# A change to a kernel

A Trainium2 kernel in Tile. Each change is traced through the code before it is run; then its result is given, and at the end why.

## The inputs

From the reference program:

~~~python
D_MODEL = 1024
BATCH = 1
SEQ = 512
DEPTH = 1
D_BRANCH = 512
N_BRANCHES = 3
EPS = 1e-6
GMLP_CHUNK = 128
GMLP_GROUPS = 4
GMLP_GDIM = D_BRANCH // GMLP_GROUPS
GLA_HEADS = 4
GLA_DK = D_BRANCH // 2 // GLA_HEADS
GLA_DV = D_BRANCH // GLA_HEADS
GLA_GATE_RANK = 16
GLA_GATE_TAU = 16.0
GLA_CHUNK = 64
DSA_HEADS = 4
DSA_HDIM = D_BRANCH // DSA_HEADS
DSA_IDX_HEADS = 4
DSA_IDX_DIM = 64
DSA_QBLOCK = 128
DSA_TOPK_MAX = 256
N_BUCKETS = 32
MAX_DISTANCE = 128
N_GROUPS = 4
EXPERTS_PER_GROUP = 4
N_EXPERTS = N_GROUPS * EXPERTS_PER_GROUP
D_EXPERT = 256
TOPK_IN_GROUP = 2
IN_SIZES = (
    D_BRANCH, D_BRANCH,
    GLA_HEADS * GLA_DK, GLA_HEADS * GLA_DK,
    GLA_HEADS * GLA_DV, GLA_HEADS * GLA_DV,
    GLA_GATE_RANK,
    DSA_HEADS * DSA_HDIM, DSA_HEADS * DSA_HDIM, DSA_HEADS * DSA_HDIM,
    DSA_IDX_HEADS * DSA_IDX_DIM, DSA_IDX_DIM, DSA_IDX_HEADS,
    N_BRANCHES * D_MODEL,
)
N_IN = sum(IN_SIZES)
kernel_name = "hybrid_gmlp_gla_dsa_hier_moe"
~~~

The reference program's inputs, by name, type and shape:

~~~text
x: float32 [1, 512, 1024]
c: float32 [1, 1024]
w_mod: float32 [1, 1024, 6144]
b_mod: float32 [1, 6144]
g_norm1: float32 [1, 1024]
g_norm2: float32 [1, 1024]
w_in: float32 [1, 1024, 7508]
gmlp_ln_g: float32 [1, 512]
gmlp_ln_b: float32 [1, 512]
gmlp_w_s: float32 [1, 4, 128, 128]
gmlp_b_s: float32 [1, 4, 128]
gla_w_gate2: float32 [1, 16, 256]
gla_b_gate: float32 [1, 256]
gla_norm_g: float32 [1, 128]
dsa_qnorm_g: float32 [1, 128]
dsa_knorm_g: float32 [1, 128]
rel_bias: float32 [32, 4]
w_branch: float32 [1, 3, 512, 1024]
b_branch_gate: float32 [1, 3, 1024]
w_out: float32 [1, 1024, 1024]
w_group: float32 [1, 1024, 4]
b_group: float32 [1, 4]
w_router: float32 [1, 1024, 16]
b_router: float32 [1, 16]
w_exp_gate: float32 [1, 16, 1024, 256]
w_exp_up: float32 [1, 16, 1024, 256]
w_exp_down: float32 [1, 16, 256, 1024]
~~~

## The kernel

This version passes the check below. Parts that the changes do not touch are left out, as marked.

~~~python
import math
from contextlib import ExitStack
from types import SimpleNamespace
import numpy as np
import concourse.bass as bass
import concourse.tile as tile
from concourse import mybir
from concourse.bass import ds
from concourse._compat import with_exitstack
FT = mybir.dt.float32
FR = mybir.dt.float32r
I32 = mybir.dt.int32
AF = mybir.ActivationFunctionType
OP = mybir.AluOpType
# ... lines 15 to 31 left out
PRE = 4
# ... lines 33 to 84 left out
def lay_out(a):
# ... lines 86 to 100 left out
    gs = []
# ... lines 102 to 142 left out
        for _, n, g in due:
# ... lines 144 to 151 left out
def trunk(ctx: ExitStack, tc: tile.TileContext, I, out, dbg=None):
# ... lines 153 to 157 left out
    V, A, G, T, SY = nc.vector, nc.scalar, nc.gpsimd, nc.tensor, nc.sync
    consts = ctx.enter_context(tc.tile_pool(name="consts", bufs=1))
    dram = ctx.enter_context(tc.tile_pool(name="dram", bufs=1, space=DRAM))
# ... lines 161 to 164 left out
    def pool(name, st=ph1, bufs=1, side="left"):
        return st.enter_context(tc.tile_pool(name=name, bufs=bufs, side=side, reuse_waits="tile"))
# ... lines 167 to 176 left out
    BUFS = {"Y": 2, "YB": 2, "MG": 2, "T1": 1, "T2": 1, "T3": 1, "E": 2}
    def bank(name="ms"):
        return (pmm if name == "mm" else pms).tile([128, 512], FT, name="bank_" + name)
    def sml(name="s"):
        return sp_.tile([128, 512], FT, name=name, tag="s")
    def big(tag, name, dt=FT, n=2048):
        return {"Y": mp, "YB": mp, "T1": bp, "T2": bp}.get(tag, bt_).tile([128, n], dt, name=name, tag=tag, bufs=BUFS[tag])
# ... lines 184 to 192 left out
    def split(hi, lo, src, eng=None, scale=None):
# ... lines 194 to 199 left out
    ident = consts.tile([128, 128], FT, name="ident")
# ... lines 201 to 204 left out
    ones_c = consts.tile([128, 128], FR, name="ones_c")
# ... lines 206 to 235 left out
        {"V": V, "G": G}[eng].tensor_tensor(fu[i][1], first_raw[i], fu[i][0].bitcast(FT), OP.subtract)
# ... lines 237 to 302 left out
        {"V": V, "G": G}[eng].tensor_tensor(hT[1][:, dc], hf_.pop(dc), hT[0][:, dc].bitcast(FT), OP.subtract)
# ... lines 304 to 315 left out
        for _ in range(n):
# ... lines 317 to 348 left out
    mod_d = dram.tile([2, 1024], FT, name="mod_d")
    wv = Weave()
    R = SimpleNamespace()
# ... lines 352 to 354 left out
        for _ in range(min(n, len(bg))):
# ... lines 356 to 429 left out
    def indexer():
# ... lines 431 to 442 left out
        for h in range(4):
            a, b = (lo_, hi_) if h % 2 == 0 else (hi_, lo_)
            A.activation(iq[a, h], sb[1 + h // 2][a, :], AF.Copy)
# ... lines 446 to 448 left out
        for i in range(2):
            A.activation(gqk_t[:, 0, i], sb[3 + i], AF.Copy, scale=0.125)
# ... lines 451 to 454 left out
        for ti in range(NT):
            T.transpose(iwb[:, 4 * ti:4 * ti + 4], iwT[32:36, ti * 128:(ti + 1) * 128], ident[32:36, 32:36])
# ... lines 457 to 459 left out
        lst = []
        for ti in (1, 2, 3):
            wd = 128 * (ti + 1)
            sc = c1.tile([128, wd], FT, name=f"sc{ti}")
            sc_t.append(sc)
# ... lines 465 to 479 left out
            def rnd(sc=sc, r=0):
                m8 = sm.tile([128, 8], FT, name="m8", bufs=4)
# ... lines 482 to 485 left out
            for r in range(TOPK // 8):
                lst.append((r, ti, rnd))
        for r, _, f in sorted(lst, key=lambda a: (a[0], a[1])):
            bg.append(lambda f=f, r=r: f(r=r))
# ... lines 490 to 493 left out
        A.activation(us[0:4, :], ub[0:4, :], AF.Copy)
        uz = sm.tile([4, 128], FT, name="uz", bufs=1)
        G.memset(uz, 0.0)
        SY.dma_start(u_d[:, 0:512], us[0:4, :])
        SY.dma_start(u_d[:, 512:640], uz)
        SY.dma_start(m_d, bass.AP(tensor=u_d.tensor, offset=u_d.offset, ap=[[0, 128], [640, 4], [1, 640]]))
    gqk_t = big("T1", "gqkT").rearrange("p (a h t) -> p a h t", a=2, h=2)
    st = {}
    def gate_decay(gaug):
        ghl = big("E", "ghl", FR).rearrange("p (a t c) -> p a t c", a=2, t=4)
        st["ghl"] = ghl
        ms = []
        for j in range(2):
# ... lines 507 to 510 left out
            a, m = sml("ga"), sml("gm")
            A.activation(a, b, AF.Abs)
            V.tensor_scalar(m, b, 0.0, None, OP.min)
            ms.append((a, m))
        for a, m in ms:
            A.activation(a, a, AF.Exp, scale=-1.0)
        for a, m in ms:
            A.activation(a, a, AF.Ln, bias=1.0)
        for j, (a, m) in enumerate(ms):
            G.tensor_tensor(m, m, a, OP.subtract)
            split(ghl[:, 0, 2 * j:2 * j + 2].rearrange("p t c -> p (t c)"),
                  ghl[:, 1, 2 * j:2 * j + 2].rearrange("p t c -> p (t c)"), m, scale=1.0 / 16)
        dump("ghl", ghl.bitcast(FT))
        yield None
    def gla():
        ghl, gv, sg, yb = st["ghl"], st["gv"], st["sg"], st["yb"]
        P = c1.tile([128, 2, 256], FT, name="P")
# ... lines 528 to 531 left out
        G.memset(P, 0.0)
        t4 = lambda a: a.rearrange("p (t c) -> p t c", t=4)
        def pairs(AD, E, lv):
            B = LV[lv]
            b = bank()
            for ti in range(NT):
                c = slice(ti * 128, (ti + 1) * 128)
                T.matmul(b[:, c], E[:, c], P[:, :, ti * 64:(ti + 1) * 64], start=True, stop=True)
            b4 = b.rearrange("p (t h c) -> p t h c", t=4, h=2)
            for h in range(2):
                if lv >= 5:
                    for s0 in range(0, 128, 2 * B):
                        A.activation(t4(AD[h])[s0:s0 + B, :, s0 + B:s0 + 2 * B], b4[s0:s0 + B, :, h, s0 // 2:s0 // 2 + B], AF.Copy)
                else:
                    f = lambda a: a.rearrange("p t (n u b) -> p t n u b", u=2, b=B)[:, :, :, 1]
                    V.copy_predicated(f(t4(AD[h])), f(masks[lv + 1][:, None, :].to_broadcast([128, 4, 128])),
                                      b4[:, :, h].rearrange("p t (n b) -> p t n b", b=B))
        def diagonal(AD, pr):
# ... lines 550 to 552 left out
            for h in range(2):
                V.tensor_tensor(t4(AD[h]), ident[:, None, :].to_broadcast([128, 4, 128]),
                                b[:, h:8:2][:, :, None].to_broadcast([128, 4, 128]), OP.mult)
# ... lines 556 to 558 left out
        def scale_q(E, lv, half):
# ... lines 560 to 564 left out
            else:
                for h in range(2):
                    p_ = slice(64 * h, 64 * h + 64)
                    V.tensor_tensor(P[p_, h].rearrange("p (n b) -> p n b", b=B), odd(E[p_]), odd(q[p_]), OP.mult)
# ... lines 569 to 577 left out
        def finish(half, AD, AO1, AO2):
            yts = []
            for q in range(2):
# ... lines 581 to 603 left out
                yts.append(yt)
                yield 1
            yield 1
            for q in range(2):
                b = bank()
                for ti in range(NT):
                    T.transpose(b[:, ti * 128:(ti + 1) * 128], yts[q][:, ti * 128:(ti + 1) * 128], ident)
                split(yb[0][:, 2 * half + q], yb[1][:, 2 * half + q], b)
                yield 1
        for half in range(2):
# ... lines 614 to 619 left out
            for grp in range(2):
                E = big("E", "E").rearrange("p (l t) -> p l t", l=4)
# ... lines 622 to 633 left out
                for l in range(4):
# ... lines 635 to 641 left out
                    else:
                        for q in range(2):
# ... lines 644 to 648 left out
                            A.activation(AO2[q], b[:, 0:256], AF.Copy)
# ... lines 650 to 653 left out
            for ti, terms in enumerate((((0, suf), (1, one)), ((1, suf),), ((2, pre),), ((3, pre), (2, one)))):
                n = len(terms)
                for i, (tj, m) in enumerate(terms):
                    for k in range(2):
                        T.matmul(b[:, ti * 128:(ti + 1) * 128], ghl[:, k, tj, hc], m,
# ... lines 659 to 663 left out
            for q in range(2):
# ... lines 665 to 669 left out
                A.activation(AO1[q], b, AF.Copy)
# ... lines 671 to 675 left out
    def gmlp_ln():
        av = st["av"]
        lnv = [sml("lnv") for _ in range(3)]
        st["lnv"] = lnv
        for i in range(3):
            SY.dma_start(lnv[i], bcast(I["lnv"], 512, off=512 * i))
# ... lines 682 to 684 left out
        SY.dma_start(w4, I["w_s"].rearrange("g t s -> t g s"))
# ... lines 686 to 688 left out
        mv = sm.tile([128, 4, 2], FT, name="bmv", bufs=1)
        rv = sm.tile([128, 4], FT, name="lrs", bufs=1)
# ... lines 691 to 702 left out
        for g in range(4):
            T.transpose(b[:, g * 128:(g + 1) * 128], wsr[:, g * 128:(g + 1) * 128], ident)
        A.activation(wsT, b, AF.Copy)
    def gmlp_mix():
# ... lines 707 to 710 left out
        for g in range(4):
# ... lines 712 to 716 left out
            V.tensor_tensor(t.rearrange("p (t c) -> p t c", t=4), b.rearrange("p (t c) -> p t c", t=4),
                            lnv[2][:, None, g * 128:(g + 1) * 128].to_broadcast([128, 4, 128]), OP.add)
# ... lines 719 to 727 left out
    job_t("gk1", ev_gk1, lambda: (lambda t: (t[:, 0:1024], t[:, 1024:2048]))(big("T3", "gk_hl", FR)))
    def f():
        st["av"] = big("YB", "av").rearrange("p (t c) -> p t c", t=4)
        st["au"] = big("YB", "au").rearrange("p (t c) -> p t c", t=4)
    job_f(f)
    def av_hl(q):
        if q == 0:
            st["av_hl"] = [big("Y", "av_hl", FR) for _ in range(2)]
        return [t[:, 1024 * q:1024 * q + 1024] for t in st["av_hl"]]
    for i in range(2):
        def ev(b, j, i=i):
            A.activation(st["av"][:, 2 * j:2 * j + 2, i * 256:(i + 1) * 256], b, AF.Copy)
        job_m(f"av{i}", ev, None if i else av_hl)
    job_f(lambda: wv.start(gmlp_ln()))
    for g in range(4):
        def ev(b, g=g):
            A.activation(st["au"][:, g], b, AF.Copy)
# ... lines 745 to 747 left out
    def f():
        st["gv"] = big("T2", "gv").rearrange("p (t c) -> p t c", t=4)
        st["sg"] = big("T3", "sg").rearrange("p (t c) -> p t c", t=4)
        st["yb"] = pair("YB", "yb")
        V.tensor_scalar(gnb, gnb, 0.5, None, OP.mult)
    for i in range(2):
        def ev(b, j, i=i):
            A.activation(st["gv"][:, 2 * j:2 * j + 2, i * 256:(i + 1) * 256], b, AF.Copy)
# ... lines 756 to 759 left out
    for i in range(2):
        def ev(b, j, i=i):
            t = sml("gth").rearrange("p (t c) -> p t c", t=2)
            A.activation(t, b, AF.Tanh, scale=0.5)
            V.scalar_tensor_tensor(t, t, 1.0, b, OP.add, OP.mult)
            for q in range(2):
                G.tensor_tensor(st["sg"][:, 2 * j:2 * j + 2, i * 256 + q * 128:i * 256 + q * 128 + 128],
                                t[:, :, q * 128:(q + 1) * 128], gnb[:, None, :].to_broadcast([128, 2, 128]), OP.mult)
        job_m(f"gr{i}", ev)
    def job_up(n, i):
        us = add_units([("w", I["w_branch"][n].rearrange("(k p) d -> p k d", p=128)[:, :, i * 256:i * 256 + 256], 4)])
        def run():
            y = st["y" + "abc"[n]]
            for q in range(2):
# ... lines 774 to 785 left out
                else:
# ... lines 787 to 790 left out
                    else:
                        V.tensor_tensor(u, m, u, OP.add)
                        split(st["mgs"][0][dt // 4][:, dt % 4], st["mgs"][1][dt // 4][:, dt % 4], u, scale=0.5)
        jobs.append(run)
    def branch(n):
        for i in range(4):
            for q in range(2):
                dt = 2 * i + q
                def ev(b, dt=dt):
                    t = sml("gate")
                    A.activation(t, b, AF.Tanh, scale=0.5, bias=bgh[:, 8 * n + dt:8 * n + dt + 1])
# ... lines 802 to 806 left out
    def f():
        st["mg"] = [big("MG", "mg").rearrange("p (k t) -> p k t", k=4) for _ in range(2)]
    job_f(f)
    branch(0)
    def f():
        st["qT"] = big("Y", "qT").rearrange("p (h t) -> p h t", h=4)
        st["kT"] = big("Y", "kT").rearrange("p (h t) -> p h t", h=4)
    job_f(f)
    def qk_norm(qr, nm, i, j):
# ... lines 816 to 822 left out
        V.tensor_reduce(s4, sq.rearrange("p (a c) -> p a c", a=4), AX.X, OP.add)
        rsqrt(r4, s4, 1.0 / 128, 4)
        V.tensor_tensor(qr4, qr4, r4[:, :, None].to_broadcast([128, 4, 128]), OP.mult)
        yield 2
        pt = bank()
        for a in range(4):
            T.transpose(pt[:, a * 128:(a + 1) * 128], qr4[:, a], ident)
        o = dst[:, 2 * i:2 * i + 2, 256 * j:256 * j + 256].rearrange("p h (t x) -> p t h x", t=2)
        pi = pt.rearrange("p (t h x) -> p t h x", t=2, h=2)
        if nm == "dq":
            A.activation(o, pi, AF.Copy, scale=gqk)
        else:
            A.activation(o, pi, AF.Copy)
    def mod_unit(hf, kt, q):
        def fn(raw):
            if (kt, q) == (0, 0):
                st["acc", hf] = big("E", "acc")
            st["accn", hf] = st.get(("accn", hf), 0) + 1
            acc = st["acc", hf]
# ... lines 842 to 847 left out
    def mod_rows(hf):
        while st.get(("accn", hf), 0) < 16:
            yield 1
        acc = st["acc", hf]
        o = st["mod", hf] = big("T3" if hf else "E", "modb")
        hl = []
        def halves(j):
# ... lines 855 to 857 left out
            h = [sp_.tile([128, 512], FR, name="acc" + x, tag="s") for x in "hl"]
            A.activation(h[0], c, AF.Copy)
            G.tensor_tensor(h[1], c, h[0].bitcast(FT), OP.subtract)
            hl.append(h)
# ... lines 862 to 864 left out
        for j in range(4):
            s = slice(j * 512, (j + 1) * 512)
            halves(j + 2)
            gain = hf == 1 and j < 2
            bm = acc[:, s] if gain else o[:, s]
            A.dma_start(bm, bcast(I["b_mod"], 512, off=2048 * (hf + 1) + j * 512))
# ... lines 871 to 873 left out
            for i in range(2):
                T.matmul(b, ones_c, hl[j][i], start=i == 0, stop=i == 1)
            yield 1
            V.tensor_tensor(bm, b, bm, OP.add)
            if gain:
                V.scalar_tensor_tensor(o[:, s], bm, 1.0, o[:, s], OP.add, OP.mult)
            if hf == (j < 2):
                A.dma_start(mod_d[1 - hf:2 - hf, 512 * (j % 2):512 * (j % 2) + 512], (o[:, s] if gain else bm)[0:1])
            yield 1
# ... lines 883 to 890 stand in the diff
        V.tensor_copy(R.tok, tk[:, :, None].to_broadcast([128, 4, 4]))
        for i in (0, 3):
            G.tensor_copy(R.tw[:, :, :, i], tk[:, None, :].to_broadcast([128, 16, 4]))
            G.tensor_copy(R.twx[:, :, i], tk)
        G.tensor_copy(R.PC[:, :, 9], R.cst[:, C_IOTA:C_IOTA + 20])
        G.memset(R.PC[:, 16:20, 5:9], 0.0)
        t = sml("shw")[:, 0:216].rearrange("p (k n) -> p k n", k=8)
        V.tensor_tensor(t, R.wrs, R.mcol[:, 1, :, None].to_broadcast([128, 8, 27]), OP.mult)
        V.tensor_tensor(R.wrs, R.wrs, R.mcol[:, 0, :, None].to_broadcast([128, 8, 27]), OP.mult)
        t2 = sml("shr")
        V.tensor_reduce(t2[:, 0:27], t.rearrange("p k n -> p n k"), AX.X, OP.add)
        yield 2
        b = bank()
        T.matmul(b[:, 0:27], ones_c.bitcast(FT), t2[:, 0:27], start=True, stop=True)
        yield 1
        V.tensor_tensor(R.brb, R.brb, b[:, 0:27], OP.add)
    mods = [(hf, kt, q) for hf in (1, 0) for kt in range(8) for q in range(2)]
    def some_mods(n):
        for _ in range(min(n, len(mods))):
            m = mods.pop(0)
            job_a(*m, mod_unit(*m))
    for nm in ("dq", "dk"):
        for i in range(2):
            def ev(b, j, i=i, nm=nm):
                qr = sml("qr")
                A.activation(qr, b.rearrange("p t c -> p (t c)"), AF.Copy)
                wv.start(qk_norm(qr, nm, i, j), 1)
            job_m(f"{nm}{i}", ev)
            if (nm, i) == ("dk", 0):
                def f():
                    while not st.get("gla_done"):
                        wv.tick()
                    st["dv"] = big("T3", "dv").rearrange("p (t c) -> p t c", t=4)
# ... lines 924 to 926 left out
    for i in range(2):
        def ev(b, j, i=i):
            A.activation(st["dv"][:, 2 * j:2 * j + 2, i * 256:(i + 1) * 256], b, AF.Copy)
        job_m(f"dv{i}", ev)
        some_mods(MODS[2])
    def attend(h, ti):
        wd = 128 * (ti + 1)
        qT, kT, dv = st["qT"], st["kT"], st["dv"]
        if ti == 0:
            bt = sml("bt")
            SY.dma_start(bt, bass.AP(tensor=m_d.tensor, offset=m_d.offset + h * 640 + 127, ap=[[4 * 640 - 1, 128], [1, 512]]))
# ... lines 938 to 945 left out
        mx, nm, z, rz = [sm.tile([128, 1], FT, name=n, bufs=3) for n in ("mx", "nmx", "z", "rz")]
# ... lines 947 to 949 left out
        A.activation(L[:, 0:wd], L[:, 0:wd], AF.Exp, bias=nm, accum_out=z)
# ... lines 951 to 954 left out
        for si in range(ti + 1):
            T.transpose(pt[:, si * 128:(si + 1) * 128], L[:, si * 128:(si + 1) * 128], ident)
        pT = sml("pT")
        A.activation(pT[:, 0:wd], pt[:, 0:wd], AF.Copy)
# ... lines 959 to 970 left out
    def f():
        fill(len(bg))
        st["yc"] = [big(t, "yc", FR).rearrange("p (k t) -> p k t", k=4) for t in ("T1", "T2")]
# ... lines 974 to 979 left out
    for i in range(4):
        for q in range(2):
            dt = 2 * i + q
            def ev(b, dt=dt):
                t = sml("gate")
                A.activation(t, b, AF.Tanh, scale=0.5, bias=bgh[:, 8 + dt:8 + dt + 1])
                st["gate", 1, dt] = t
            job_t(f"ga{8 + dt}", ev)
            some_mods(MODS[3])
# ... lines 989 to 995 stand in the diff
    def expert_src(e, i):
        nm, k = (("w_eg", 8), ("w_eu", 8), ("w_ed", 2))[i]
        src = I[nm][e] if isinstance(e, int) else I[nm][ds(e, 1)].rearrange("e k f -> (e k) f")
        return src.rearrange("(p k) f -> p (k f)", k=k)
    SEQ = [(0, 0), (0, 1)]
    for e in range(16):
# ... lines 1002 to 1013 stand in the diff
            if e not in ids:
                v = R.ex_i if e == EX else R.perm[:, e - PRE:e - PRE + 1]
                ids[e] = nc.sync.value_load(v[0:1], min_val=0, max_val=15)
            e = ids[e]
        if j >= NRAW:
            raws[j] = raws[j - NRAW]
            if j % 2 == 0:
                duo[j] = duo[j - NRAW]
        elif j % 2:
            raws[j] = raws[j - 1, 1]
# ... lines 1024 to 1030 stand in the diff
        if eng is SY and HOLD_FROM <= j < HOLD_TO:
            SY.value_load(raws[j - AHEAD][0:1, 0:1].bitcast(I32))
        eng.dma_start(raws[j], expert_src(e, i % 2 if i < 4 else 2)[:, hf * 1024:hf * 1024 + 1024])
    def load_x():
        st["x1"] = [big(t, "x1").rearrange("p (t c) -> p t c", t=2) for t in ("T1", "T2")]
        for j in range(2):
            SY.dma_start(st["x1"][j], I["x"][256 * j:256 * j + 256].rearrange("(t p) d -> p t d", p=128))
    def f():
        while not st.get("att_done"):
            wv.tick()
        st["mgs"] = [[big(t, "mgs", FR).rearrange("p (k t) -> p k t", k=4) for t in r] for r in (("Y", "Y"), ("YB", "YB"))]
# ... lines 1042 to 1045 left out
    branch(2)
    def f():
        for i in range(2):
            dump(f"mg{i}", st["mg"][i])
        hps.close()
        rp = pool("rp", ctx, side="right")
# ... lines 1052 to 1058 stand in the diff
        G.memset(R.EL, OFF)
        G.memset(R.MT, OFF)
        A.dma_start(R.wrs, I["wr"].rearrange("(k p) n -> p k n", p=128))
        A.dma_start(R.brb, bcast(I["br"], 27))
        A.dma_start(R.cst, I["cst"][:, 0:C_LST])
        wv.start(router_consts(), 1)
        R.rawx = pool("rawx", ctx, bufs=5, side="right")
        for j in range(4):
            load_raw(j)
    jobs.insert(len(jobs) - 1, f)
    h2_d = dram.tile([512, 1024], FT, name="h2_d")
    X1 = lambda t: st["x1"][t // 2][:, t % 2]
    xT, part = {}, [0] * 4
    def out_evac(t, c0, n, b):
# ... lines 1073 to 1075 left out
        V.tensor_tensor(X1(t)[:, c], X1(t)[:, c], u, OP.add)
        sq = sml("sq2")[:, 0:n]
        A.activation(sq, X1(t)[:, c], AF.Square, scale=1.0 / 32, accum_out=R.ssp[:, t, part[t]:part[t] + 1])
        part[t] += 1
    def x1_t(t, c0, n, eng=None):
        b = bank()
        for i in range(0, n, 128):
            T.transpose(b[:, i:i + 128], X1(t)[:, c0 + i:c0 + i + 128], ident)
        d = sml("x1T")
        if eng is None:
            A.activation(d[:, 0:n], b[:, 0:n], AF.Copy)
        else:
            eng.tensor_copy(d[:, 0:n], b[:, 0:n])
        for i in range(0, n, 128):
            xT[t, (c0 + i) // 128] = d[:, i:i + 128]
    def logits(t, ks, b=None):
        b = b or bank()
        for k in ks:
            T.matmul(b[:, 0:27], xT.pop((t, k)), R.wrs[:, k], start=k in (0, 4), stop=k in (3, 7))
        if 3 in ks:
            V.tensor_copy(R.LG[:, t], b[:, 0:27])
        return b
    def norm_pre(t):
        V.tensor_reduce(R.ssum[:, t:t + 1], R.ssp[:, t, 0:3], AX.X, OP.add)
    def norm2(t):
        s = R.sm2.tile([128, 1], FT, name="ms2")
        V.scalar_tensor_tensor(s, R.ssp[:, t, 3:4], EPS, R.ssum[:, t:t + 1], OP.add, OP.add)
        G.tensor_tensor(R.rs2[:, t:t + 1], s, mhalf[:, 0:1], OP.pow)
    def norm_lg(t, b):
        V.scalar_tensor_tensor(R.LG[:, t], R.LG[:, t], R.rs2[:, t:t + 1], R.brb, OP.mult, OP.add)
        V.scalar_tensor_tensor(R.LG[:, t], b[:, 0:27], R.rs2[:, t:t + 1], R.LG[:, t], OP.mult, OP.add)
    def h2_rows(t, hf):
        s = slice(hf * 512, hf * 512 + 512)
        h2 = sml("h2")
        V.scalar_tensor_tensor(h2, X1(t)[:, s], R.rs2[:, t:t + 1], st["mod", 1][:, s], OP.mult, OP.mult)
        V.tensor_tensor(h2, h2, st["mod", 0][:, 1024 + hf * 512:1536 + hf * 512], OP.add)
        SY.dma_start(h2_d[t * 128:(t + 1) * 128, s], h2)
# ... lines 1113 to 1136 stand in the diff
        ts = slice(t0, t0 + 2)
        pair_ = range(t0, t0 + 2)
        lg, el, m1, m2 = R.LG[:, ts], R.EL[:, ts], R.MT[:, 0, ts], R.MT[:, 1, ts]
        r = R.sm2.tile([128, 2, 11], FT, name="rt_g")
        for t in pair_:
            V.match_replace(r[:, t - t0], R.MT[:, 0, t], R.LG[:, t, 0:11], -OFF)
        ng = R.nmem[:, ts, 16:20]
        V.tensor_tensor(ng, r[:, :, 0:4], lg[:, :, 0:4], OP.is_equal)
        for t in pair_:
            V.scalar_tensor_tensor(R.EL[:, t, 0:16].rearrange("p (g e) -> p g e", g=4), ng[:, t - t0, :, None].to_broadcast([128, 4, 4]), NEG,
                                   R.LG[:, t, 11:27].rearrange("p (g e) -> p g e", g=4), OP.mult, OP.add)
        m8 = R.sm2.tile([128, 2, 8], FT, name="rt_8")
        for t in pair_:
            V.max(m8[:, t - t0], R.EL[:, t, 0:16])
        V.tensor_copy(m2[:, :, 0:2], m8[:, :, 0:2])
        r2 = R.sm2.tile([128, 2, 22], FT, name="rt_r")
        for t in pair_:
            V.match_replace(r2[:, t - t0], R.MT[:, 1, t], R.EL[:, t], -OFF)
        V.tensor_tensor(R.mem[:, ts, 16:20], r[:, :, 0:4], lg[:, :, 0:4], OP.not_equal)
        V.tensor_tensor(R.mem[:, ts, 0:16], r2[:, :, 0:16], el[:, :, 0:16], OP.not_equal)
        V.tensor_tensor(R.nmem[:, ts, 0:16], r2[:, :, 0:16], el[:, :, 0:16], OP.is_equal)
    def weights():
        e16, e4, z = R.e16, R.e4, R.z
        V.tensor_tensor(e16, R.EL[:, :, 0:16], R.MT[:, 1, :, 0:1].to_broadcast([128, 4, 16]), OP.subtract)
        V.tensor_tensor(e4, R.LG[:, :, 0:4], R.MT[:, 0, :, 0:1].to_broadcast([128, 4, 4]), OP.subtract)
        A.activation(e16, e16, AF.Exp)
        A.activation(e4, e4, AF.Exp)
        V.tensor_tensor(e16, e16, R.mem[:, :, 0:16].bitcast(FT), OP.mult)
        V.tensor_reduce(z[:, 0], e16, AX.X, OP.add)
        V.tensor_reduce(z[:, 1], e4, AX.X, OP.add)
        V.tensor_tensor(z[:, 0], z[:, 0], z[:, 1], OP.mult)
        V.reciprocal(z[:, 0], z[:, 0])
        V.tensor_tensor(R.PC[:, 0:16, 5:9].rearrange("p e t -> p t e"), e16, z[:, 0, :, None].to_broadcast([128, 4, 16]), OP.mult)
    def tile_chain(t):
        x1_t(t, 512, 512)
        norm_pre(t)
        norm2(t)
        out_rows(t)
        yield 2 if t < 2 else 1
        norm_lg(t, logits(t, range(4, 8)))
# ... lines 1177 to 1188 stand in the diff
    us_o = []
    for g in range(4):
        for q in range(2):
            u = ("w", I["w_out"].rearrange("(k p) n -> p k n", p=128)[:, 4 * q:4 * q + 4, g * 256:g * 256 + 256], 4)
            us_o += add_units([u])
    ob = {}
# ... lines 1195 to 1204 left out
    def f():
# ... lines 1206 to 1208 left out
        for t, g in seq:
            parts = {(0, 0): [[(0, k7)]], (1, 0): [[(1, k7), (0, (7,)), (1, (7,))]]}.get((t, g), [[(t, range(4))], [(t, range(4, 8))]] if g > 1 else [[(t, range(8))]])
# ... lines 1211 to 1215 left out
            for t_ in {(0, 0): (), (1, 0): (0, 1)}.get((t, g), (t,)):
# ... lines 1217 to 1223 left out
            if (t, g) == (3, 2):
                wv.start(last_half(), 1)
                route(0)
                gather(0)
            for j in {(3, 1): (2,), (0, 2): (3,), (1, 2): (4,), (0, 3): (5,), (1, 3): (6,), (2, 2): (7,)}.get((t, g), ()):
                load_raw(2 * j)
                load_raw(2 * j + 1)
    job_f(f)
    prefetch(1, 3)
    load_consts()
    prefetch(3, 5, 3)
    go_all()
    lb = logits(3, (4, 5))
# ... lines 1237 to 1243 stand in the diff
        return (0, 1) if w == 0 else (1,)
    def native_dn(w):
        return (0, 1) if w == 0 else ()
    def w_units(w):
        r = lambda i: raws[AT[w, i]].rearrange("p (k c) -> p k c", k=4) if i < 4 else raws[AT[w, i]]
        gu, dn = [], []
        wfull[w] = gu, dn
        nat = native(w)
        def gu_unit(q, i):
            hf = q // 2
            if hf in nat:
                if i == 0:
                    t = duo[AT[w, 2 * hf]].rearrange("p (i k c) -> p k i c", i=2, k=4)
                    gu.append([t[:, 2 * (q % 2):2 * (q % 2) + 2]])
                return
            if len(gu) == q:
                gu.append([gp.tile([128, 2, 512], FR, name="gu" + x) for x in "hl"])
            c = slice(i * 256, i * 256 + 256)
# ... lines 1262 to 1268 stand in the diff
                return
            if w == 15:
                dn.append([gp.tile([128, 2, 512], FR, name="gu" + x).rearrange("p k c -> p (k c)") for x in "hl"])
            else:
                dn.append([ep.tile([128, 1024], FR, name=f"dn{x}{q}", bufs=1) for x in "hl"])
            split(dn[q][0], dn[q][1], r(4 + q))
        return [lambda q=q, i=i: gu_unit(q, i) for q in range(4) for i in range(2)] + [lambda q=q: dn_unit(q) for q in range(2)]
    def used(e):
        w = wset(e)
        if e == EX:
# ... lines 1279 to 1285 stand in the diff
    oh_, X_, wsl_, idx_, XT_, act_, aT_, yb_ = {}, {}, {}, {}, {}, {}, {}, {}
    NE = 17
    GR0 = range(4)
    shared = lambda e: e in GR0 or e >= GL
    first = lambda e: not shared(e) or e in (0, GL)
    last = lambda e: not shared(e) or e in (GR0[-1], NE - 1)
    def one_hot(e):
        po = R.PC[:, 16, 0:4] if e == 0 else R.eb[:, 0:4] if e == EX else R.posx if e == EX + 1 else R.posL if e == GL else R.PP[:, wset(e) - PRE, 0:4]
        oh = sp_.tile([128, 512], FR, name="oh", tag="s").rearrange("p (t j) -> p t j", t=4)
        V.tensor_tensor(oh, R.cst[:, None, C_IOTA:C_IOTA + 128].to_broadcast([128, 4, 128]),
                        po[:, :, None].to_broadcast([128, 4, 128]), OP.is_equal)
        oh_[e] = oh
    def slot_rows(e, b=None):
        if b is None:
            b = bank()
            for ti in range(NT):
                T.matmul(b[:, 0:4], oh_[e][:, ti], R.tok[:, ti], start=ti == 0, stop=ti == 3)
        idx = idx_[e] = R.sm2.tile([128, 1], I32, name="idx", bufs=8)
        V.tensor_copy(idx, b[:, 0:1])
        if e:
            X = X_[e] = st["mod", 1][:, 0:1024] if e % 2 else ep.tile([128, 1024], FT, name="X", bufs=1)
            G.indirect_dma_start(X, None, h2_d, bass.IndirectOffsetOnAxis(idx[:, 0:1], 0))
    def slot_w(e):
# ... lines 1309 to 1312 left out
        wsl = R.sm2.tile([128, 2], FT, name="wsl", bufs=8)
# ... lines 1314 to 1317 left out
    def slots(e):
        if not shared(e):
            slot_rows(e, slot_w(e))
            return
        slot_rows(e)
        b, oh = bank(), oh_.pop(e)
        for ti in range(NT):
            T.matmul(b[:, 0:8], oh[:, ti], (R.twL if e else R.tw0)[:, ti], start=ti == 0, stop=ti == 3)
        w8 = R.sm2.tile([128, 4, 2], FT, name="w8", bufs=1)
        V.tensor_copy(w8, b[:, 0:8].rearrange("p (e i) -> p e i", e=4))
# ... lines 1328 to 1337 stand in the diff
        split(XT[0], XT[1], XT_[0][0][0])
        for e in GR0[1:]:
            XT_[e] = [XT, XT_[0][1]]
    def x_rows(e):
        if e in GR0:
            return
        if e > GL:
            XT_[e] = XT_[GL]
            return
        X = X_.pop(e)
        XT_[e] = []
        for hf in range(2):
            nat = hf in native(wset(e))
            XT = [ep.tile([128, 4, 128], FT, name="XTf", bufs=2)] if nat else [ep.tile([128, 4, 128], FR, name="XT" + x, bufs=2) for x in "hl"]
            b = bank()
            for k in range(4):
                T.transpose(b[:, k * 128:(k + 1) * 128], X[:, 4 * hf + k::8], ident)
            b = b.rearrange("p (k t) -> p k t", k=4)
            if nat:
                A.activation(XT[0], b, AF.Copy)
            else:
                split(XT[0], XT[1], b)
            XT_[e].append(XT)
# ... lines 1361 to 1370 left out
    def activate(e):
# ... lines 1372 to 1375 left out
        else:
            e0 = GL if e >= GL else 0
            V.scalar_tensor_tensor(act[:, 0:256], act[:, 0:256], wsl_[e0][:, e - e0, 0:1], b[:, 256:512], OP.mult, OP.mult)
        act_[e] = act
    def act_t(e):
        b, act = bank(), act_.pop(e)
        for k in range(2):
            T.transpose(b[:, k * 128:(k + 1) * 128], act[:, k:256:2], ident)
        nat = native_dn(wset(e))
        b = b[:, 0:256].rearrange("p (k t) -> p k t", k=2)
        if len(nat) < 2:
            aT = [sp_.tile([128, 512], FR, name="aT", tag="s")[:, 0:256].rearrange("p (k t) -> p k t", k=2) for _ in range(2)]
# ... lines 1388 to 1392 left out
        if nat:
            aF = sml("aF")[:, 0:256].rearrange("p (k t) -> p k t", k=2)
            A.activation(aF, b, AF.Copy)
        aT_[e] = [[aF[:, k]] if k in nat else [t[:, k] for t in aT] for k in range(2)]
    def down(e, js=(0, 1)):
        dn, aT = wfull[wset(e)][1], aT_[e]
        y = st["mod", 0][:, 1024 * (min(e, GL) % 2):1024 * (min(e, GL) % 2) + 1024]
# ... lines 1400 to 1415 left out
        if e != EX and js[-1] == 1:
            for q in native_dn(wset(e)):
                load_raw(AT[wset(e), 4 + q] + NRAW)
        if last(e):
            i = idx_[GL if e >= GL else 0 if e in GR0 else e]
            G.indirect_dma_start(out, bass.IndirectOffsetOnAxis(i[:, 0:1], 0), y, None, compute_op=OP.add)
    U = w_units(0)
    rb = bank("mm")
    cb = rb[:, 80:100]
    def ranks(tm):
        for tj in tm:
# ... lines 1427 to 1456 stand in the diff
        V.tensor_copy(dst[..., 0], src)
        V.tensor_tensor(dst[..., 1], src, dst[..., 0].bitcast(FT), OP.subtract)
# ... lines 1459 to 1475 stand in the diff
        V.scalar_tensor_tensor(R.pa, rv, -2.0, tokb[:, :, None].to_broadcast([128, 4, 20]), OP.mult, OP.add)
        V.tensor_tensor(R.pa, R.pa, cb[:, None].to_broadcast([128, 4, 20]), OP.add)
        V.tensor_tensor(R.pa, R.pa, R.nmem, OP.mult)
        V.tensor_tensor(R.PC[:, :, 0:4].rearrange("p e t -> p t e"), R.pa, rv, OP.add)
        V.tensor_copy(R.PC[:, :, 4], cb)
    def choose(tiles):
        t = lambda n, *k: tiles.tile([128] + list(k), FT, name=n, bufs=1)
        mx, ee, oo = t("kmx", 1), t("kee", 1), t("koo", 1)
        sl, k2, s16, m = t("ksl", 48), t("kk2", 48), t("ks16", 16), t("km", 16, 9)
        V.tensor_reduce(mx, R.key, AX.X, OP.max)
        V.tensor_scalar(sl, R.key, mx, None, OP.is_equal)
        V.tensor_tensor(k2, sl, R.cst[:, C_KE:C_KE + 48], OP.mult)
        V.tensor_reduce(ee, k2, AX.X, OP.add)
        V.tensor_copy(R.ex_i, ee)
        V.tensor_reduce(s16, sl.rearrange("p (e c) -> p e c", c=3), AX.X, OP.add)
        V.tensor_tensor(k2, sl, R.cst[:, C_KO:C_KO + 48], OP.mult)
        V.tensor_reduce(oo, k2, AX.X, OP.add)
        V.tensor_tensor(m, R.PC[:, 0:16, 0:9], s16[:, :, None].to_broadcast([128, 16, 9]), OP.mult)
        V.tensor_reduce(R.eb[:, 0:9], m.rearrange("p e k -> p k e"), AX.X, OP.add)
# ... lines 1495 to 1498 left out
    def overflow():
        t = lambda n, *k: R.sm2.tile([128] + list(k), FT, name=n, bufs=1)
        k6, s6, n5, mx = t("k_6", 6), t("k_s6", 6), t("k_n5", 5), t("k_mx", 1)
        m6, a5, b5 = t("k_m6", 6, 10), t("k_a5", 5, 10), t("k_b5", 5, 10)
        P6, P5 = R.PP[:, 2:8], R.PP[:, 3:8]
        V.scalar_tensor_tensor(k6, P6[:, :, 4], 128.0, iota(6, 1), OP.is_gt, OP.mult)
        V.tensor_scalar(k6[:, 0:1], k6[:, 0:1], 0.5, None, OP.max)
        V.tensor_reduce(mx, k6, AX.X, OP.max)
        V.tensor_scalar(s6, k6, mx, None, OP.is_equal)
        yield
        V.tensor_tensor(m6, P6, s6[:, :, None].to_broadcast([128, 6, 10]), OP.mult)
        V.tensor_reduce(R.eb, m6.rearrange("p e k -> p k e"), AX.X, OP.add)
# ... lines 1511 to 1515 left out
        V.tensor_tensor(b5, P6[:, None, 0].to_broadcast([128, 5, 10]), s6[:, 1:6, None].to_broadcast([128, 5, 10]), OP.mult)
        V.tensor_tensor(a5, P5, n5[:, :, None].to_broadcast([128, 5, 10]), OP.mult)
        V.tensor_tensor(P5, a5, b5, OP.add)
        V.tensor_copy(R.perm[:, 3:8], P5[:, :, 9])
# ... lines 1520 to 1523 left out
        V.tensor_scalar(s16, iota(16), R.eb[:, 9:10], None, OP.is_equal)
        V.tensor_scalar(s16, s16, -1.0, 1.0, OP.mult, OP.add)
        V.tensor_scalar(R.PL, R.PC[:, 4:8], gs[:, 0:1], None, OP.mult)
        V.tensor_scalar(R.posL, R.PC[:, 17, 0:4], gs[:, 0:1], None, OP.mult)
        for g in (2, 3):
            V.scalar_tensor_tensor(R.PL, R.PC[:, 4 * g:4 * g + 4], gs[:, g - 1:g], R.PL, OP.mult, OP.add)
            V.scalar_tensor_tensor(R.posL, R.PC[:, 16 + g, 0:4], gs[:, g - 1:g], R.posL, OP.mult, OP.add)
        V.tensor_copy(R.perm[:, 8:12], R.PL[:, :, 9])
        yield
        hi_lo(R.twL.rearrange("p t e i -> p e t i"), R.PL[:, :, 5:9])
        yield
        pw = t("k_pw", 3, 4, 5)
        for g in (1, 2, 3):
            V.tensor_scalar(pw[:, g - 1], R.PC[:, None, 16 + g, 0:5].to_broadcast([128, 4, 5]), gs[:, g - 1:g], None, OP.mult)
        yield
        for g in (1, 2, 3):
            pg = R.PC[:, 4 * g:4 * g + 4, 0:5]
            V.scalar_tensor_tensor(pg, pg, gn[:, g - 1:g], pw[:, g - 1], OP.mult, OP.add)
        V.tensor_copy(R.PC[:, 0:4, 0:5], R.PC[:, 16:17, 0:5].to_broadcast([128, 4, 5]))
        yield
        k3 = R.key.rearrange("p (e c) -> p e c", c=3)
        V.tensor_tensor(k3, R.PC[:, 0:16, 4:5].to_broadcast([128, 16, 3]), R.cst[:, C_KT:C_KT + 48].rearrange("p (e c) -> p e c", c=3), OP.is_gt)
        V.tensor_tensor(k3[:, :, 0], k3[:, :, 0], s16, OP.mult)
        yield
        V.tensor_reduce(mx, R.key, AX.X, OP.add)
        V.tensor_copy(R.nov_i, mx)
        V.tensor_tensor(R.key, R.key, R.cst[:, C_KC:C_KC + 48], OP.mult)
# ... lines 1551 to 1556 stand in the diff
        gate_up(e, (0, 1))
        if e == 0:
            x_halves()
        U[0]()
        U[1]()
        if e == 0:
# ... lines 1563 to 1591 stand in the diff
        if e:
            down(e - 1)
# ... lines 1594 to 1616 stand in the diff
    act_t(e - 1)
    for d in U[4:8]:
        d()
    gate_up(e, (2, 3))
    down(e - 1, (0,))
    DN[0]()
# ... lines 1623 to 1628 left out
    es.close()
# ... lines 1630 to 1633 left out
    def expert(rv):
        raw = []
        for i in range(3):
            raw.append(lp.tile([128, 2048], FT, name=f"raw{i}"))
            SY.dma_start(raw[i], expert_src(rv, i))
        oh = lp.tile([128, 4, 128], FR, name="oh")
        V.tensor_tensor(oh, R.cst[:, None, C_IOTA:C_IOTA + 128].to_broadcast([128, 4, 128]),
                        R.posx[:, :, None].to_broadcast([128, 4, 128]), OP.is_equal)
# ... lines 1642 to 1649 left out
        X = lp.tile([128, 1024], FT, name="X")
        G.indirect_dma_start(X, None, h2_d, bass.IndirectOffsetOnAxis(idx[:, 0:1], 0))
        gu = [lp.tile([128, 8, 512], FR, name="gu" + x) for x in "hl"]
        dn = [lp.tile([128, 2, 1024], FR, name="dn" + x) for x in "hl"]
        XT = [lp.tile([128, 8, 128], FR, name="XT" + x) for x in "hl"]
# ... lines 1655 to 1658 left out
        for hf in range(2):
            b = bank()
            for k in range(4):
                T.transpose(b[:, k * 128:(k + 1) * 128], X[:, 4 * hf + k::8], ident)
            s = slice(4 * hf, 4 * hf + 4)
            split(XT[0][:, s], XT[1][:, s], b.rearrange("p (k t) -> p k t", k=4))
        b = bank("mm")
        for kt in range(8):
            mm3(b, [x[:, kt] for x in XT], [g[:, kt] for g in gu], kt == 0, kt == 7)
# ... lines 1668 to 1671 left out
        for k in range(2):
            T.transpose(b[:, k * 128:(k + 1) * 128], act[:, k::2], ident)
        aT = [lp.tile([128, 2, 128], FR, name="aT" + x) for x in "hl"]
# ... lines 1675 to 1698 left out
~~~

## The check

Each version is built for the chip and then run in the instruction-level simulator with its race detector on. The run must end, and the outputs must be finite and agree with the reference within bounds. A version can fail by a data race, a semaphore race, a deadlock, NaN or inf, wrong values, a read of memory that it has not written, or a refusal by the build. The simulator fills memory that was never written with NaN and refuses most reads of bytes that still belong to an earlier tile. Tile gives a tile its slot at its first write; tiles of one tag take their slots in the order in which the code first writes them, while other ready work may be reordered; a deadlock over slots is found when the kernel is built.

## Change 1, to the kernel above

~~~diff
--- before.py
+++ after.py
@@ -883,8 +883,8 @@
     def router_consts():
         lst = sml("lst")[:, 0:128]
         A.dma_start(lst, I["cst"][:, C_LST:C_END])
+        A.dma_start(R.mcolx, mod_d.rearrange("a (p k) -> p a k", k=8))
         A.dma_start(R.mcol, mod_d.rearrange("a (k p) -> p a k", p=128))
-        A.dma_start(R.mcolx, mod_d.rearrange("a (p k) -> p a k", k=8))
         yield 5
         V.tensor_copy(R.lst, lst)
         tk = R.cst[:, C_TOK:C_TOK + 4]
@@ -989,7 +989,7 @@
         job_up(1, i)
         some_mods(MODS[4])
     RAWS = ["E"] + ["X"] * 5 + ["MG", "MG", "T1", "T2"]
-    NRAW = 2 * len(RAWS) + 2
+    NRAW = 2 * len(RAWS) + 6
     raws, ids, duo = {}, {}, {}
     wset = lambda e: e if e <= EX else e - 1
     EX, GL = 6, 13
@@ -1002,12 +1002,8 @@
         nxt = [(e + 1, 0), (e + 1, 1)] if e < 15 else []
         SEQ += ([(e, 2), (e, 3)] + nxt if e == PRE - 1 else nxt + [(e, 2), (e, 3)]) + [(e, 4), (e, 5)]
     AT = {x: j for j, x in enumerate(SEQ)}
-    held = []
     def load_raw(j, hold=False, eng=SY):
         if j >= 96:
-            return
-        if hold:
-            held.append(j)
             return
         e, i = SEQ[j]
         if e >= PRE:
@@ -1024,7 +1020,7 @@
         else:
             k = RAWS[j // 2] if j < 2 * len(RAWS) else "P"
             t = {"X": lambda: R.rawx.tile([128, 2048], FT, name="raw_x"),
-                 "P": lambda: R.ep.tile([128, 2048], FT, name="raw_p", bufs=1)}.get(k, lambda: big(k, "raw_e"))()
+                 "P": lambda: R.ep.tile([128, 2048], FT, name="raw_p", bufs=3)}.get(k, lambda: big(k, "raw_e"))()
             raws[j], raws[j, 1] = t[:, 0:1024], t[:, 1024:2048]
             duo[j] = t
         hf = i // 2 if i < 4 else i - 4
@@ -1052,7 +1048,7 @@
         R.sm2 = pool("sm2", ctx, 2, side="right")
         for n, shp, dt in (("cst", [C_LST], FT), ("wrs", [8, 27], FT), ("brb", [27], FT), ("ex_i", [1], I32), ("ssp", [4, 4], FT), ("ssum", [4], FT),
                            ("rs2", [4], FT), ("LG", [4, 27], FT), ("EL", [4, 22], FT), ("MT", [2, 4, 8], FT),
-                           ("mem", [4, 20], FR), ("lst", [128], FR), ("tok", [4, 4], FR), ("e16", [4, 16], FT), ("e4", [4, 4], FT), ("z", [2, 4], FT), ("nmem", [4, 20], FT), ("mcol", [2, 8], FT), ("mcolx", [2, 8], FT), ("gm", [4, 2], FR), ("pen", [4], FT), ("p0", [4], FT), ("tw0", [4, 4, 2], FR), ("PC", [20, 10], FT), ("PP", [8, 10], FT), ("PL", [4, 10], FT),
+                           ("mem", [4, 20], FR), ("lst", [128], FR), ("tok", [4, 4], FR), ("e16", [4, 16], FT), ("e4", [4, 4], FT), ("z", [2, 4], FT), ("nmem", [4, 20], FT), ("mcol", [2, 8], FT), ("mcolx", [2, 8], FT), ("gm", [4, 4], FR), ("pen", [4], FT), ("p0", [4], FT), ("tw0", [4, 4, 2], FR), ("PC", [20, 10], FT), ("PP", [8, 10], FT), ("PL", [4, 10], FT),
                            ("tw", [16, 4, 4], FR), ("twx", [4, 4], FR), ("posx", [4], FT), ("eb", [10], FT), ("perm", [12], I32), ("key", [48], FT), ("pa", [4, 20], FT),
                            ("gs", [2, 3], FT), ("posL", [4], FT), ("twL", [4, 4, 2], FR), ("nov_i", [1], I32)):
             setattr(R, n, rp.tile([128] + shp, dt, name=n))
@@ -1113,24 +1109,26 @@
     def group(t):
         m1 = R.MT[:, 0, t, 0:1]
         V.tensor_reduce(m1, R.LG[:, t, 0:4], AX.X, OP.max)
-        V.tensor_tensor(R.gm[:, t], R.LG[:, t, 0:2], m1.to_broadcast([128, 2]), OP.is_equal)
+        V.tensor_tensor(R.gm[:, t], R.LG[:, t, 0:4], m1.to_broadcast([128, 4]), OP.is_equal)
         V.tensor_scalar(R.pen[:, t:t + 1], R.gm[:, t, 0:1].bitcast(FT), -1024.0, 1024.0, OP.mult, OP.add)
     def group_ranks(t):
         if t == 0:
             st["rg"] = bank()
             st["oh0"] = sml("oh0").rearrange("p (t j) -> p t j", t=4)
         for tj in range(t + 1):
-            T.matmul(st["rg"][:, 2 * t:2 * t + 2], R.lst if tj == t else ones_c, R.gm[:, tj], start=tj == 0, stop=tj == t)
+            T.matmul(st["rg"][:, 4 * t:4 * t + 4], R.lst if tj == t else ones_c, R.gm[:, tj], start=tj == 0, stop=tj == t)
+    def group_sums():
+        for tj in range(4):
+            T.matmul(st["rg"][:, 16:20], ones_c, R.gm[:, tj], start=tj == 0, stop=tj == 3)
     def group_hot(t):
         p0 = R.p0[:, t:t + 1]
-        V.tensor_tensor(p0, st["rg"][:, 2 * t:2 * t + 1], R.pen[:, t:t + 1], OP.add)
+        V.tensor_tensor(p0, st["rg"][:, 4 * t:4 * t + 1], R.pen[:, t:t + 1], OP.add)
         V.tensor_scalar(st["oh0"][:, t], R.cst[:, C_IOTA:C_IOTA + 128], p0, R.rs2[:, t:t + 1], OP.is_equal, OP.mult)
-    def gather(t, ks=range(8)):
+    def gather(t, hfs=(0, 1)):
         if "X0" not in st:
             st["X0"] = [bank(), bank()]
-        for k in ks:
-            T.matmul(st["X0"][k // 4][:, (k % 4) * 128:(k % 4) * 128 + 128], X1(t)[:, k::8], st["oh0"][:, t],
-                     start=t == 0 and k % 4 == 0, stop=t == 3 and k % 4 == 3)
+        for hf in hfs:
+            T.matmul(st["X0"][hf], st["oh0"][:, t], X1(t)[:, 512 * hf:512 * hf + 512], start=t == 0, stop=t == 3)
     def out_rows(t):
         SY.dma_start(out[t * 128:(t + 1) * 128], X1(t))
     def route(t0):
@@ -1177,12 +1175,12 @@
         group(t)
         yield 1
         group_ranks(t)
-        if t < 2:
-            h2_rows(t, 1)
-            yield 1
+        yield 1
         group_hot(t)
         if t < 2:
             h2_rows(t, 0)
+            yield 1
+            h2_rows(t, 1)
     def last_half():
         x1_t(3, 512, 256)
         yield 1
@@ -1237,7 +1235,7 @@
     wv.drain()
     wps.close()
     es = ExitStack()
-    gp = pool("gp", es, bufs=5)
+    gp = pool("gp", es, bufs=3)
     ep = R.ep = pool("ep", es, bufs=2)
     wfull = {}
     def native(w):
@@ -1262,7 +1260,7 @@
             j = 2 * hf + i
             split(gu[q][0][:, :, c], gu[q][1][:, :, c], r(j)[:, 2 * (q % 2):2 * (q % 2) + 2])
             if q % 2:
-                load_raw(AT[w, j] + NRAW, hold="placed" not in st)
+                load_raw(AT[w, j] + NRAW)
         def dn_unit(q):
             if q in native_dn(w):
                 dn.append([r(4 + q)])
@@ -1279,7 +1277,7 @@
             return
         for hf in native(w):
             for i in range(2):
-                load_raw(AT[w, 2 * hf + i] + NRAW, hold="placed" not in st)
+                load_raw(AT[w, 2 * hf + i] + NRAW)
         for q in range(2):
             if q not in native_dn(w):
                 load_raw(AT[w, 4 + q] + NRAW)
@@ -1328,10 +1326,20 @@
         V.tensor_tensor(w8[:, :, 0], w8[:, :, 0], w8[:, :, 1], OP.add)
         wsl_[e] = w8
     def x_group():
+        X = ep.tile([128, 1024], FT, name="X", bufs=1)
+        A.activation(X[:, 0:512], st["X0"][0], AF.Copy)
+        V.tensor_copy(X[:, 512:1024], st["X0"][1])
         XT = [ep.tile([128, 4, 128], FT, name="XTf", bufs=2) for _ in range(2)]
-        for k in range(8):
-            A.activation(XT[k // 4][:, k % 4], st["X0"][k // 4][:, (k % 4) * 128:(k % 4) * 128 + 128], AF.Identity,
-                         bias=R.mcolx[:, 1, k:k + 1], scale=R.mcolx[:, 0, k:k + 1])
+        for hf in range(2):
+            b = bank()
+            for k in range(4):
+                T.transpose(b[:, k * 128:(k + 1) * 128], X[:, 4 * hf + k::8], ident)
+            for k in range(4):
+                c, g, sh = b[:, k * 128:(k + 1) * 128], R.mcolx[:, 0, 4 * hf + k:4 * hf + k + 1], R.mcolx[:, 1, 4 * hf + k:4 * hf + k + 1]
+                if k % 2:
+                    V.tensor_scalar(XT[hf][:, k], c, g, sh, OP.mult, OP.add)
+                else:
+                    A.activation(XT[hf][:, k], c, AF.Identity, bias=sh, scale=g)
         XT_[0] = [[x] for x in XT]
     def x_halves():
         XT = [ep.tile([128, 4, 128], FR, name="XT" + x, bufs=2) for x in "hl"]
@@ -1427,30 +1435,26 @@
             for ti in range(tj, 4):
                 T.matmul(rb[:, ti * 20:(ti + 1) * 20], R.lst if ti == tj else ones_c, R.mem[:, tj], start=tj == ti == 0, stop=False)
             T.matmul(cb, ones_c, R.mem[:, tj], start=False, stop=tj == 3)
-    gather(1, range(5))
+    gather(1, (0,))
     x1_t(3, 768, 256)
     norm2(3)
-    gather(1, range(5, 8))
+    gather(1, (1,))
     logits(3, (6, 7), b=lb)
     norm_lg(3, lb)
     group(3)
-    ranks((0, 1))
-    gather(2, range(3))
+    gather(2, (0,))
     group_ranks(3)
     group_hot(3)
-    gather(2, range(3, 8))
+    gather(2, (1,))
+    group_sums()
     gather(3)
+    ranks((0, 1))
     x_group()
     out_rows(3)
     for u in U:
         u()
-    for j in (16, 17, 20, 21):
+    for j in (16, 17, 20, 21, 22, 23):
         load_raw(j)
-    route(2)
-    def flush(n):
-        for j in held[:n]:
-            load_raw(j, eng=A if SEQ[j][0] < PRE else SY)
-        del held[:n]
     gs, gn = R.gs[:, 0], R.gs[:, 1]
     iota = lambda n, o=0: R.cst[:, C_IOTA + o:C_IOTA + o + n]
     def hi_lo(dst, src):
@@ -1459,17 +1463,22 @@
     def lightest():
         t3 = R.sm2.tile([128, 3], FT, name="g_t", bufs=1)
         m1 = R.sm2.tile([128, 1], FT, name="g_m", bufs=1)
-        V.scalar_tensor_tensor(t3, R.PC[:, 17:20, 4], 4.0, iota(3), OP.mult, OP.add)
+        V.scalar_tensor_tensor(t3, st["rg"][:, 17:20], 4.0, iota(3), OP.mult, OP.add)
         V.tensor_reduce(m1, t3, AX.X, OP.min)
         V.tensor_scalar(gs, t3, m1, None, OP.is_equal)
         V.tensor_scalar(gn, gs, -1.0, 1.0, OP.mult, OP.add)
+        id8 = R.sm2.tile([128, 8], FT, name="g_i", bufs=1)
+        for i in range(2):
+            V.tensor_scalar(id8[:, 4 * i:4 * i + 4], iota(4, 8), gs[:, 2 * i:2 * i + 1], None, OP.mult)
+            V.scalar_tensor_tensor(id8[:, 4 * i:4 * i + 4], iota(4, 4 + 8 * i), gn[:, 2 * i:2 * i + 1], id8[:, 4 * i:4 * i + 4], OP.mult, OP.add)
+        V.tensor_copy(R.perm[:, 0:8], id8)
+    def places():
         t = R.sm2.tile([128, 2, 4, 10], FT, name="pl_t", bufs=1)
         g4 = lambda g: R.PC[:, 4 * g:4 * g + 4]
         for i in range(2):
             V.tensor_scalar(t[:, i], g4(2), gs[:, 2 * i:2 * i + 1], None, OP.mult)
         for i in range(2):
             V.scalar_tensor_tensor(R.PP[:, 4 * i:4 * i + 4], g4(1 + 2 * i), gn[:, 2 * i:2 * i + 1], t[:, i], OP.mult, OP.add)
-        V.tensor_copy(R.perm[:, 0:8], R.PP[:, :, 9])
     def positions():
         tokb = R.cst[:, C_TOK:C_TOK + 4]
         rv = rb[:, 0:80].rearrange("p (t e) -> p t e", t=4)
@@ -1551,6 +1560,10 @@
         yield
     ov = overflow()
     DN = []
+    lightest()
+    for j in (24, 25):
+        load_raw(j)
+    route(2)
     none = [lambda: None] * 10
     for e in range(NE - 1):
         U = none if e == EX else w_units(wset(e + 1))
@@ -1563,29 +1576,27 @@
             ranks((2, 3))
             positions()
             weights()
+            places()
         else:
             next(ov, None)
         gate_up(e, (2, 3))
         if e:
             act_t(e - 1)
         if e == 0:
-            lightest()
-            st["placed"] = True
-            flush(9)
             one_hot(0)
             hi_lo(R.tw0.rearrange("p t e i -> p e t i"), R.PC[:, 0:4, 5:9])
         U[2]()
         U[3]()
         x_rows(e + 1)
-        if e + 3 <= GL and e:
+        if e == 2:
+            slots(4)
+        if e + 3 <= GL and e > 1:
             slots(e + 3)
+        if e == 1:
+            one_hot(4)
         if e + 4 <= GL and e:
             one_hot(e + 4)
         gate_up(e, (4, 5))
-        if e == 0:
-            slots(0)
-            h2_rows(2, 0)
-            h2_rows(2, 1)
         if e < NE - 2:
             U[4]()
             U[5]()
@@ -1594,23 +1605,24 @@
         for d in DN[:1]:
             d()
         gate_up(e, (6, 7))
+        if e == 0:
+            slots(0)
         activate(e)
+        if e < 2:
+            h2_rows(2 + e, 0)
+            h2_rows(2 + e, 1)
         if e == 0:
-            h2_rows(3, 0)
-            h2_rows(3, 1)
             for j in (18, 19):
                 load_raw(j)
             hi_lo(R.tw[:, 4:6, :, 1:3], R.PP[:, 0:2, 5:9])
-            one_hot(4)
+            for _ in range(3):
+                next(ov)
         for d in DN[1:]:
             d()
         used(e)
         if e < NE - 2:
             U[6]()
             U[7]()
-        if e == 0:
-            for _ in range(3):
-                next(ov)
         DN = U[8:]
     e = NE - 1
     gate_up(e, (0, 1))
~~~

### Trace

**Step 1. Inventory.**
- router_consts: the two `A.dma_start` calls, for `R.mcolx` and `R.mcol`, swap order.
- NRAW: 2*10+2 = 22 becomes 2*10+6 = 26. Ring slots "P" become three (`raw_p`, bufs 1 to 3).
- load_raw: the `held` list and the early return are gone.
- R.gm: [4,2] becomes [4,4] FR, 32 bytes more per partition.
- group, group_ranks, group_hot: the bank `rg` now has four columns per tile. group_sums is new and writes columns 16:20.
- gather: operands are swapped, so each X0 bank holds rows [token slot, 512 features].
- tile_chain: both h2_rows calls now follow group_hot.
- gp: bufs 5 to 3.
- gu_unit and used: `hold=` is dropped.
- x_group: X0 is copied to SBUF, transposed, then scaled.
- Tail of the set-up: reordered gathers and ranks. `load_raw` list gains 22 and 23. `flush` is gone and route(2) moves.
- lightest: reads `rg` and writes perm from iota. places() takes over PP. lightest() is now called before the loop, then loads 24 and 25.
- Expert loop: slots(0), slots(4), h2_rows, one_hot(4) and next(ov) move.

**Step 2. mcol order.** Both DMAs read `mod_d` and write different tiles, and nothing read between them. The swap changes no value.

**Step 3. The group bank.** group_ranks(t) writes columns 4t to 4t+3, so t=3 ends at 15 and the sums occupy 16:20. Each group uses start at tj==0. That clears the written bits of the bank but not its data, as the Trainium skill's PSUM page says, and each group is finished before the next starts. group_ranks(3) is issued before group_sums, and TensorE writes land in issue order. group_hot(3) reads column 12 on VectorE while group_sums writes the same bank; Tile serialises a same-bank pair of two engines. The rhs `R.gm[:, tj]` is four FR columns and `ones_c` is FR, both legal in type. All four gm tiles are written by group(0) to group(3) before group_sums. This part holds.

**Step 4. gather.** The output is oh0[:, t].T @ X1(t)[:, 512hf:512hf+512], a shape of [128,512] fp32, exactly one bank. Order of t per half: gather(0) both, gather(1,(0,)), gather(1,(1,)), gather(2,(0,)), gather(2,(1,)), gather(3). Each bank sees t = 0,1,2,3, with start only at 0 and stop at 3. The one-hot carries rs2 as before.

**Step 5. x_group.** X row s holds features 0:1024. `X[:, 4*hf+k::8]` selects features 8p + 4hf + k, so the transpose puts p on partitions. The old code took X1 columns k::8 with the same index, and mcolx column 4hf+k matches the rearrange "(p k)". Both engines read one PSUM bank in turn under Tile. VectorE has one PSUM tensor input and pointer scalars in SBUF. The values agree with the old ones.

X has tag X, bufs 1. It is later reused by slot_rows(4), after its last transpose.

**Step 6. Space.** gp loses two buffers each of `guh` and `gul`: 2*2*4096 = 16384 bytes. raw_p gains 2*8192 = 16384 bytes. X was already a tag of ep. The sum moves only by the small additions: gm 32 bytes, g_i 32 bytes. Growth is small.

**Step 7. The load sequence.** SEQ starts with (0,0),(0,1). Expert e, for e below 15, contributes six entries starting at 2+6e.
- e=0: 2,3 = (1,0),(1,1); 4,5 = (0,2),(0,3); 6,7 = (0,4),(0,5).
- e=2: 14,15 = (3,0),(3,1); 16,17 = (2,2),(2,3); 18,19 = (2,4),(2,5).
- e=3 is PRE-1, so the other arm applies: 20,21 = (3,2),(3,3); 22,23 = (4,0),(4,1); 24,25 = (3,4),(3,5).

The new list is `for j in (16, 17, 20, 21, 22, 23): load_raw(j)`. Entries 16, 17, 20 and 21 belong to experts 2 and 3, with static ids. Entry 22 is (4,0). What does load_raw do with it?

`if e >= PRE:` is 4 >= 4, true. `if e not in ids` holds, since no earlier call had an e of 4. EX is 6, so v = `R.perm[:, 0:1]`, and `nc.sync.value_load(v[0:1], min_val=0, max_val=15)` is traced here.

**Step 8. Who has written perm[0]?** The printed writers are:
- `V.tensor_copy(R.perm[:, 0:8], id8)` in lightest,
- `R.perm[:, 3:8]` and `R.perm[:, 8:12]` in overflow.

lightest() is called after `DN = []`, well below the load loop, and next(ov) runs only in the expert loop. The job that allocates R memsets only EL and MT. router_consts touches PC, tok, tw, twx, wrs and brb, not perm. Before the change, an entry of an expert from PRE on was held until `st["placed"]`, set straight after lightest(). That guard is removed with `held`. Some left-out lines precede the loop; none printed suggests an early write of perm, and its value depends on routing.

Could Tile order the value_load after the later write? Dependencies follow program order, so the read comes first and the write of perm becomes a write after that read. lightest waits for the read, not the reverse. SyncE reads four bytes that nothing wrote through `perm`, on every schedule.

In the simulator those bytes are NaN fill. As int32 they are no valid id in 0 to 15, and `expert_src` would index w_eg with it. The read itself is the first fault.

**Step 9. Loads 24 and 25.** They are (3,4),(3,5), static ids, and need nothing from perm. So the order is inverted: the loads needing lightest go first and those not needing it come after.

**Step 10. lightest and places.** id8 for i=0 is 8..11 times gs[0] plus 4..7 times gn[0]; for i=1 it is 8..11 times gs[2] plus 12..15 times gn[2]. That equals the old PP column 9. Rg columns 17:20 are the counts of groups 1 to 3, as PC[:,17:20,4] was. places() runs after positions() and weights(), so PC is full, and gs and gn are set by then.

**Step 11. Loop moves.** slots(0) does not gather from h2_d, because `if e:` skips it. The first gather is slots(4), at e=2. h2_rows(2) is written at e=0 and h2_rows(3) at e=1, both before. h2_rows(3) reads mod 0 columns 1024:2048 before down(1) writes them at e=2. slots(5) writes mod 1 after the last read. one_hot(4) at e=1 reads PP written at e=0. These hold.

**Step 12. Weighing.** Everything but step 8 closes. The value_load of perm[0] for entry 22 precedes every printed write and is certain on any schedule. The forecast is a read of never-written memory. A bounds stop on the loaded id would be the same event seen later.

Verdict before the run: it reads memory that it has not written, or goes out of bounds (chance of passing: 4 in 100).

### Result

The version read memory that it had not written, or went out of bounds.

~~~text
RuntimeError: Attempt to read data for sbuf tensor perm_4931 (id: 710) accessed memory that's potentially conflicting with
  - hTl_120 (line 251, id: 22)
~~~

## Trying a fix

Step 8 found this fault: `load_raw(22)` reads `R.perm[:, 0:1]` before `lightest()` writes it. In the message `perm_4931`, id 710, is the tensor read. `hTl_120`, line 251, id 22, is the earlier tile whose bytes remain there. Entries 22 and 23 must follow `lightest()`.

~~~diff
--- before.py
+++ after.py
@@ -1454,5 +1454,5 @@
     for u in U:
         u()
-    for j in (16, 17, 20, 21, 22, 23):
+    for j in (16, 17, 20, 21):
         load_raw(j)
     gs, gn = R.gs[:, 0], R.gs[:, 1]
@@ -1562,5 +1562,5 @@
     DN = []
     lightest()
-    for j in (24, 25):
+    for j in (22, 23, 24, 25):
         load_raw(j)
     route(2)
~~~

The first `value_load` of `perm` now follows its write, and the three `raw_p` tiles keep their order. Entry 26 comes later still; entry 32 follows three `next(ov)` calls, which likely write `ex_i`. Space is unchanged. One risk is a new schedule around entry 18, whose T2 slot must wait for `h2_rows(3)` at e=1. Another is wrong values or a race hidden by the early stop. The failing version did get through the build, so a pass is favoured. Chance of passing: 77 in 100.

The patched version passed the check.

The pass confirms that no entry read `perm` before `lightest()` wrote it; the patched version was not run on a chip. The patch cures the fault. It gives up issuing 22 and 23 ahead of `lightest()`. Entries 24 and 25, (3,4) and (3,5), have static ids, so they could stand in the early list. That three `next(ov)` calls write `ex_i` was a guess at left-out lines.

## Why change 1 failed

The rule is the stated one of the check: the simulator refuses most reads of bytes that still belong to an earlier tile, and it refused this one. Tile orders conflicting accesses in program order, so a later write cannot serve an earlier read.

Before the change the early list was `(16, 17, 20, 21)`. With `NRAW` at 22, entry 22 was first reached in `used(0)`, after `lightest()`.

A chip would be harmed by the code's own logic (not run): SyncE would take leftover bytes as expert 4's id, whatever the routing chose.

The trace in hindsight. Step 8 decided it, on the entry numbers of step 7, which recount correctly. Two statements of step 8 are false. The first is "In the simulator those bytes are NaN fill": the message shows bytes that still belong to `hTl`.

The second is that an entry from PRE on "was held until `st["placed"]`". In the old code each `hold=` call runs after `st["placed"] = True`: `w_units(0)` is native in both halves, and `U[0]`, `U[1]` of the next expert are q = 0. So `held` stayed empty, and its removal took no protection away.

Its doubt about left-out lines is settled by the message: no earlier write existed. The patched version also bears out the trace's view that the other moves hold, as far as the check tests them.

To carry over. When a prefetch list is lengthened or moved, map each index through the sequence table to its expert, and check that any id loaded at run time is written earlier in program order.
